# A change to a kernel

A Trainium2 kernel in raw Bass. Each change is traced through the code before it is run; then its result is given, and at the end why.

## The inputs

From the reference program:

~~~python
D_MODEL = 1024
BATCH = 1
SEQ = 1024
DEPTH = 2
QBLOCK = 128
WINDOW = 128
EPS = 1e-6
ROPE_THETA = 10000.0
MLA_HEADS = D_MODEL // 128
MLA_Q_RANK = D_MODEL // 4
MLA_KV_RANK = D_MODEL // 8
MLA_NOPE = 64
MLA_ROPE = 32
MLA_V = 64
SWA_HEADS = D_MODEL // 128
SWA_KV_HEADS = SWA_HEADS // 4
SWA_HEAD_DIM = 64
FOX_HEADS = D_MODEL // 64
FOX_HEAD_DIM = 64
FOX_WIDTH = FOX_HEADS * FOX_HEAD_DIM
FORGET_BIAS_INIT = 2.0
EVEN_WIDTH = MLA_HEADS * MLA_V + SWA_HEADS * SWA_HEAD_DIM
EVEN_SPLITS = (MLA_Q_RANK, MLA_KV_RANK, MLA_ROPE, SWA_HEADS * SWA_HEAD_DIM,
               SWA_KV_HEADS * SWA_HEAD_DIM, SWA_KV_HEADS * SWA_HEAD_DIM, EVEN_WIDTH)
ODD_SPLITS = (FOX_WIDTH, FOX_WIDTH, FOX_WIDTH, FOX_HEADS, FOX_WIDTH)
N_EVEN = (DEPTH + 1) // 2
N_ODD = DEPTH // 2
DEPTH_2 = 1
MIX_WIDTH = D_MODEL
MLSTM_WIDTH = D_MODEL // 2
MLSTM_HEADS = 4
MLSTM_HEAD_DIM = MLSTM_WIDTH // MLSTM_HEADS
CHUNK = 64
CONV_WIDTH = 4
POOL_WIDTH = MIX_WIDTH - MLSTM_WIDTH
MEM_LEN = 256
def setup_inputs(seed=0):
    out = dict(first_inputs(seed))
    for name, value in second_inputs(seed + 1).items():
        if name != "x":
            out[name + "_2"] = value
    return out
def setup_inputs(seed=0):
    import zlib
    import numpy as np
    out = dict(_drawn_inputs(seed))
    spreads = {}
    factors = {'e_g_in': 3.056,
     'e_g_q_a': 8.0,
     'e_g_kv_a': 8.0,
     'e_sinks': 36.514,
     'b_i_2': 64.0,
     'head_norm_g_2': 4.912,
     'router_bias_2': 2.912,
     'ln_moe_b_2': 2.853,
     'o_g_in': 8.0,
     'o_b_f': 5.364,
     'pool_scale_2': 3.677}
    for name, (base, spread) in spreads.items():
        noise = np.random.default_rng([zlib.crc32(name.encode()), seed]).standard_normal(out[name].shape)
        drawn = base * np.exp(spread * noise) if base else spread * noise
        out[name] = __import__('jax').numpy.asarray(drawn.astype(out[name].dtype))
    for name, factor in factors.items():
        out[name] = (out[name] * factor).astype(out[name].dtype)
    return out
~~~

## The kernel

This version passes the check below. Parts that the changes do not touch are left out, as marked.

~~~python
from contextlib import ExitStack
import concourse.bass as bass
from concourse import mybir
F32 = mybir.dt.float32
BF16 = mybir.dt.bfloat16
I32 = mybir.dt.int32
U32 = mybir.dt.uint32
ALU = mybir.AluOpType
ACT = mybir.ActivationFunctionType
AXX = mybir.AxisListType.X
MUL, ADD, SUB, MAX, MIN = ALU.mult, ALU.add, ALU.subtract, ALU.max, ALU.min
S = 1024
D = 1024
# ... lines 14 to 42 left out
KW = 256
class Event:
    def __init__(self, sem, base=0):
        self.sem, self.base, self.n = sem, base, 0
# ... lines 47 to 60 left out
    def wait_ge(self, event, value):
        if value > self.seen.get(id(event), 0):
            self.eng.wait_ge(event.sem, event.base + value)
            self.seen[id(event)] = value
class Chain:
    def __init__(self, eng, sem):
        self.eng, self.sem, self.n = eng, sem, 0
# ... lines 68 to 72 left out
def program(nc, x, positions, e_g_in, e_w_in, e_g_q_a, e_w_q_up, e_g_kv_a, e_w_kv_up, e_sinks, e_w_out,
# ... lines 74 to 78 left out
    with ctx:
# ... lines 80 to 86 left out
        identn = ctx.enter_context(nc.sbuf_tensor("identn", [128, 128], BF16))
# ... lines 88 to 103 left out
        HT = area(32 * KW).rearrange("p (k s) -> p k s", k=8)
        OT = area(32 * KW).rearrange("p (k s) -> p k s", k=8)
        WR = [area(16 * KW) for _ in range(4)]
        X0 = top[0]
        XB = [area(4 * KW) for _ in range(3)]
# ... lines 109 to 115 left out
        def bank(b, n=1):
            return PS[:, 512 * b:512 * (b + n)]
        def cols(buf, t):
            return buf[:, :, 128 * t:128 * t + 128]
        def tiled(buf, k):
            return buf.rearrange("p (k c) -> p k c", k=k)
# ... lines 122 to 127 left out
        def mm(o, a, b, start, stop):
            return pe.matmul(o, a, b, start=start, stop=stop)
# ... lines 130 to 141 left out
        wqk, wkv = tiled(w1[:, 0:1536], 2), w1[:, 1536:2560]
        w_g1 = tiled(weights("gates of mla", 2, 1), 8)
# ... lines 144 to 148 left out
        fw = [tiled(weights(f"fox {p}", (1, 3)[p % 2], 4), 8) for p in range(8)]
# ... lines 150 to 161 left out
        V = Waits(vec)
        C = Waits(act)
        P = Waits(pe)
        G = Waits(pool)
        Y = Waits(sync)
# ... lines 167 to 200 left out
        CQT, CKVT, KPT = OT[:, 6:8, :], w1[:, 3072:4096], OT[0:32, 4, :]
        snk = stats(8)
        ent = [stats(4) for _ in range(3)]
        an2 = [stats(8) for _ in range(3)]
# ... lines 205 to 216 left out
        def sp_entry():
# ... lines 218 to 230 left out
            for a in range(2):
                sync.dma_start(wkv[:, 512 * a:512 * a + 512].rearrange("p (h c) -> p h c", h=8),
                               up[a]).then_inc(d_w[1].sem, 16)
            load_k(w_g1, wi[:, 1184:1696], d_w[2])
# ... lines 235 to 291 left out
        def pe_entry():
            P.wait_ge(d_c, 16)
            P.wait_ge(const_done, 3)
            for i in range(NT + 2):
# ... lines 296 to 300 left out
                if 1 <= i <= NT:
# ... lines 302 to 307 left out
                    for k in range(NK):
                        m = mm(bank(6 + t % 2)[:, 0:416], HT[:, k, 128 * t:128 * t + 128], wA[:, k, :], k == 0, k == 7)
# ... lines 310 to 323 left out
        def act_entry():
# ... lines 325 to 327 left out
            for i in range(NT + 2):
# ... lines 329 to 336 left out
                if i < NT:
                    C.wait_ge(x_turned, 2 * i + 1)
                    act.activation(HT[:, 0:4, 128 * i:128 * i + 128], tiled(bank(4), 4), ACT.Copy).then_inc(ht_a.sem, 1)
# ... lines 340 to 347 left out
        def dve_entry():
# ... lines 349 to 353 left out
            for i in range(NT + 3):
# ... lines 355 to 363 left out
                if i < NT:
                    V.wait_ge(x_turned, 2 * i + 2)
                    vec.tensor_copy(HT[:, 4:8, 128 * i:128 * i + 128], tiled(bank(5), 4)).then_inc(ht_v.sem, 1)
                if i >= 3:
# ... lines 368 to 371 left out
                    vec.tensor_copy(CKVT[:, 128 * t:128 * t + 128], tb[:, 256:384])
# ... lines 373 to 389 left out
                    s = ent[(i + 1) % 3]
                    G.wait_ge(eps_done, i + 2)
                    root(s[:, 2:3], s[:, 1:2]).then_inc(pow_done.sem, 1)
                if i >= 2:
                    s = an2[(i - 2) % 3]
                    G.wait_ge(lat_eps, i - 1)
                    root(s[:, 4:6], s[:, 2:4]).then_inc(lat_root.sem, 1)
        QT8 = tiled(scr(0, 8192), 8)
        KA = [scr(32 + 4 * i, 1024) for i in range(4)]
        QTOK = [scr(48, 1024), scr(52, 1024)]
        q_proj, v_out, q_roped = event("q_projected"), event("q_and_v_out"), event("q_roped")
        q_turned, qt_a, qt_v = event("q_turned"), event("q_turned_by_act"), event("q_turned_by_dve")
        kpe_done = event("k_rope_copied")
        for e in (q_proj, v_out, q_roped, qt_a, qt_v):
            e.block(NT)
        q_turned.block(2 * NT)
        kpe_done.block(4)
        queries_over = over(v_out, qt_a, qt_v, kpe_done, q_turned)
        def pe_queries():
            meet(P, entry_over)
            landed(P, "up")
            for i in range(NT + 1):
                if i < NT:
                    P.wait_ge(v_out, i - 1)
                    sb, gb = bank(2 * (i % 2), 2), bank(6 + i % 2)
                    for n in range(2):
                        for k in range(2):
                            mm(sb[:, 512 * n:512 * n + 384], CQT[:, k, 128 * i:128 * i + 128],
                               wqk[:, k, 384 * n:384 * n + 384], k == 0, k == 1)
# ... lines 419 to 426 stand in the diff
                    P.wait_ge(qt_a, t)
                    P.wait_ge(qt_v, t)
                    for half in range(2):
                        tb = bank(4 + half)
                        for j in range(4):
                            h = 4 * half + j
                            m = tr(tb[0:96, 128 * j:128 * j + 128], QTOK[t % 2][:, 96 * h:96 * h + 96])
                        m.then_inc(q_turned.sem, 1)
        def act_queries():
            meet(C, entry_over)
            for i in range(NT + 1):
                if i < NT:
                    C.wait_ge(q_proj, i + 1)
                    C.wait_ge(q_turned, 2 * i - 2)
                    sb, gb, qt = bank(2 * (i % 2), 2), bank(6 + i % 2), QTOK[i % 2]
                    for n in range(2):
                        act.activation(qt[:, 384 * n:384 * n + 384], sb[:, 512 * n:512 * n + 384], ACT.Copy, scale=MSC)
                    act.activation(VM[:, i, :], gb, ACT.Copy, scale=0.5).then_inc(v_out.sem, 1)
                if i >= 1:
                    t = i - 1
                    C.wait_ge(q_turned, 2 * t + 1)
                    act.activation(QT8[0:96, 0:4, 128 * t:128 * t + 128], tiled(bank(4)[0:96, :], 4),
                                   ACT.Copy).then_inc(qt_a.sem, 1)
        def dve_queries():
            meet(V, entry_over)
            for i in range(NT + 1):
                if i < NT:
                    V.wait_ge(v_out, i + 1)
                    q3 = tiled(QTOK[i % 2][:, 0:768], 8)[:, :, 64:96]
# ... lines 456 to 472 left out
        at8 = [stats(8) for _ in range(6)]
        s_done, mx_done, ex_done = event("scores"), event("row_max"), event("exponentials")
        p_turned, pt_a, pt_v = event("weights_turned"), event("turned_weights_by_act"), event("turned_weights_by_dve")
        pv_done, gr_done, og_done = event("weighted_values"), event("gates_by_sums"), event("gated")
        f_pe, f_a, gate_done = event("filler_projected"), event("filler_out"), event("gate_ready")
        class Pairs:
            def __init__(self, pairs, units, gates, weights, turned_weights, gates_by_sums, gates_turned):
# ... lines 480 to 483 left out
                self.pv, self.og, self.gr = pv_done.block(2 * pairs), og_done.block(2 * pairs), gr_done.block(self.n)
# ... lines 485 to 494 left out
                self.f, self.fa = f_pe.block(units * pairs), f_a.block(units * pairs)
                self.g = gate_done.block(gates * pairs)
# ... lines 497 to 522 left out
        def turned_out(st, eng, i, h):
            t, m = i % 8, i % 4
            for c in range(1 + t // 4):
                key = ("p", i, h, c)
                if st.by_act(key) == (eng is C):
# ... lines 528 to 531 left out
        def pe_pairs(st, scores, values, filler):
            for s in range(st.n + 2):
                if s < st.n:
                    scores(s)
                if s >= 2 and (s - 2) % 4 == 3:
                    g = (s - 2) // 4
                    p, last = g // 2, 4 * (g % 2) + 3
                    P.wait_ge(og_done, st.og + g)
# ... lines 540 to 560 left out
        def act_pairs(st, exponentials, filler):
            for s in range(st.n + 1):
                if s < st.n:
                    exponentials(s)
                if s >= 1:
                    for dst, src in turned_out(st, C, s - 1, 0):
                        act.activation(dst, src, ACT.Copy).then_inc(pt_a.sem, 1)
                filler(s)
                if s >= 1:
                    for dst, src in turned_out(st, C, s - 1, 1):
                        act.activation(dst, src, ACT.Copy).then_inc(pt_a.sem, 1)
                    if s % 4 == 0 and st.by_act(("o", s // 4 - 1)):
                        st.turned(C, ("o", s // 4 - 1))
                        C.wait_ge(og_done, st.og + s // 4 - 1)
                        act.activation(st.GRT, bank(5), ACT.Copy).then_inc(pt_a.sem, 1)
        def dve_pairs(st, largest, gate, gate_ready, filler):
            for s in range(st.n + 2):
                if s < st.n:
                    largest(s)
                if 1 <= s <= st.n:
# ... lines 581 to 584 left out
                    V.wait_ge(gate_done, gate_ready(p, t))
                    if i >= 4:
                        st.turned(V, ("o", i // 4 - 1))
                    vs.done()
                    vec.tensor_tensor(tiled(st.GR[:, i % 4, :], 2), tiled(gate(p, t), 2),
                                      a8[:, 4:6].rearrange("p (h c) -> p h c", c=1).to_broadcast([128, 2, 64]),
                                      MUL).then_inc(gr_done.sem, 1)
                if s >= 2 and (s - 2) % 4 == 3:
                    g = (s - 2) // 4
                    V.wait_ge(pv_done, st.pv + g + 1)
                    st.emptied(V, ("o", g))
                    vec.tensor_tensor(OT[:, g // 2, 512 * (g % 2):512 * (g % 2) + 512], bank(6), st.GRT, MUL).then_inc(og_done.sem, 1)
                if 1 <= s <= st.n:
                    for h in range(2):
                        for dst, src in turned_out(st, V, s - 1, h):
                            vec.tensor_copy(dst, src).then_inc(pt_v.sem, 1)
                    if s % 4 == 0 and not st.by_act(("o", s // 4 - 1)):
                        st.turned(V, ("o", s // 4 - 1))
                        V.wait_ge(og_done, st.og + s // 4 - 1)
                        vec.tensor_copy(st.GRT, bank(4)).then_inc(pt_v.sem, 1)
                filler(s)
        OG = [stats(128) for _ in range(2)]
        GE = [XB[2][:, 0:256], XB[2][:, 256:512]]
        def act_gate(src, u, free):
            C.wait_ge(gate_done, free)
            act.activation(GE[u % 2][:, 0:128], src, ACT.Tanh, scale=0.5).then_inc(f_a.sem, 1)
        def dve_gate(dst, src, u, f):
            V.wait_ge(f_a, f)
            vec.scalar_tensor_tensor(dst, GE[u % 2][:, 0:128], 1.0, src, ADD, MUL).then_inc(gate_done.sem, 1)
        GT = [tiled(XB[0], 8), tiled(XB[1], 8)]
        PM = [scr(48, 1024), scr(52, 1024), scr(56, 1024)]
# ... lines 616 to 660 stand in the diff
                    m = act.activation(KA[2 * (q % 2) + h][0:64, 512 * n:512 * n + 512], zb[64 * h:64 * h + 64, :], ACT.Copy)
                m.then_inc(f_a.sem, 1)
# ... lines 663 to 683 stand in the diff
                for b in range(0, n, 512):
                    w = min(512, n - b)
                    mm(sc[:, b:b + w], QT8[0:96, 2 * p + h, 128 * t:128 * t + 128], KA[2 * (p % 2) + h][0:96, b:b + w], True,
# ... lines 687 to 697 stand in the diff
            for h in range(2):
                C.wait_ge(mx_done, mla.mx + 2 * s + h + 1)
                if 2 * s + h >= 3:
                    i, h_ = divmod(2 * s + h - 3, 2)
                    mla.turned(C, ("p", i, h_, i % 8 // 4))
                act.activation(mla.weights(s, h)[:, 0:n], bank(2 * h, 2)[:, 0:n], ACT.Exp, bias=a8[:, h:h + 1],
# ... lines 704 to 711 stand in the diff
            for h in range(2):
                V.wait_ge(s_done, mla.s + 2 * s + h + 1)
# ... lines 714 to 721 stand in the diff
        QS = [scr(12, 1024), scr(16, 1024)]
        SW = [scr(20 + 2 * i, 512) for i in range(4)]
        PW = [scr(28 + 2 * i, 512) for i in range(4)]
        DM = CST[:, C_DM:C_DM + 256]
        sw_added, sw_max, sw_exp = event("window_masked"), event("window_max"), event("window_exponentials")
        sw_turned, sw_out, sw_pv, sw_gated = event("window_turned"), event("window_turned_out"), event("window_values"), event("window_gated")
        ws_done = event("window_scores")
        for e in (sw_added, sw_max, sw_exp, sw_pv, sw_gated, ws_done):
            e.block(32)
        sw_turned.block(64)
        sw_out.block(64)
        swa_f, swa_fa, swa_g = f_pe.block(50), f_a.block(50), gate_done.block(32)
        swa_over = over(sw_gated, sw_out, f_a, gate_done, sw_turned, sw_pv)
        def pe_swa_filler(u, b, free):
            P.wait_ge(f_a, swa_fa + free)
            q, j = (u - 10) // 10, u % 10
            if free > 10:
                P.wait_ge(gate_done, swa_g + 8 * ((free - 10) // 10) + max((free - 10) % 10 - 2, 0))
            if u < 2:
                for k in range(NK):
                    m = mm(bank(b), w_skv[:, k, 0:128], HT[:, k, 512 * u:512 * u + 512], k == 0, k == 7)
            elif u < 10:
                t = u - 2
                for k in range(NK):
                    m = mm(bank(b)[:, 0:128], HT[:, k, 128 * t:128 * t + 128], w_skv[:, k, 128:256], k == 0, k == 7)
            elif j < 2:
                landed(P, "queries of swa")
                for k in range(NK):
                    m = mm(bank(b), w_sq[:, k, 128 * q:128 * q + 128], HT[:, k, 512 * j:512 * j + 512], k == 0, k == 7)
            else:
                t = j - 2
                landed(P, "gates of swa")
                for k in range(NK):
                    m = mm(bank(b)[:, 0:128], HT[:, k, 128 * t:128 * t + 128], w_g2[:, k, 128 * q:128 * q + 128], k == 0, k == 7)
            m.then_inc(f_pe.sem, 1)
        def act_swa_filler(u, b):
            C.wait_ge(f_pe, swa_f + u + 1)
            q, j = (u - 10) // 10, u % 10
            if u < 2:
# ... lines 761 to 764 left out
                m.then_inc(f_a.sem, 1)
            elif u < 10:
                act.activation(VS[:, u - 2, :], bank(b)[:, 0:128], ACT.Copy, scale=0.5).then_inc(f_a.sem, 1)
            elif j < 2:
                C.wait_ge(ws_done, 8 * (q - 1))
                act.activation(QS[q % 2][:, 512 * j:512 * j + 512], bank(b), ACT.Copy, scale=0.125).then_inc(f_a.sem, 1)
# ... lines 771 to 773 left out
        def dve_swa_filler(u, b):
            q, j = (u - 10) // 10, u % 10
            if u >= 10 and j >= 2:
                V.wait_ge(sw_gated, 8 * (q - 1))
                dve_gate(GT[q % 2][:, j - 2, :], bank(b)[:, 0:128], 8 * q + j - 2, swa_fa + u + 1)
# ... lines 779 to 789 left out
        def pe_swa():
# ... lines 791 to 794 left out
            for s in range(32 + 3):
                if s < 32:
# ... lines 797 to 801 left out
                    P.wait_ge(f_a, swa_fa + 10 + 10 * p + 2)
# ... lines 803 to 818 left out
                if 2 <= s <= 33:
# ... lines 820 to 824 left out
                    P.wait_ge(gate_done, swa_g + 8)
# ... lines 826 to 869 left out
        def dve_swa():
# ... lines 871 to 873 left out
            for s in range(32 + 2):
# ... lines 875 to 900 left out
                if s >= 2:
# ... lines 902 to 905 left out
                    V.wait_ge(gate_done, swa_g + 8 * p + t + 1)
# ... lines 907 to 909 left out
                    for h in range(2):
                        m = vec.scalar_tensor_tensor(OG[i % 2][:, 64 * h:64 * h + 64], bank(6)[:, 64 * h:64 * h + 64],
                                                     a8[:, 6 + h:7 + h], GT[p % 2][:, t, 64 * h:64 * h + 64], MUL, MUL)
# ... lines 913 to 915 left out
        def sp_window():
            wi = e_w_in[0]
            Y.wait_ge(f_pe, swa_f)
            load_k(w_skv, wi[:, 928:1184], d_w[1])
            load_k(w_g2, wi[:, 1696:2208], d_w[2])
            Y.wait_ge(pv_done, mla.pv + 8)
            load_k(w_sq, wi[:, 416:928], d_w[0])
            load_k(w_o1[0], e_w_out[0][:, 0:512], d_w[3])
            Y.wait_ge(f_pe, swa_f + 50)
# ... lines 925 to 939 left out
        def pe_out(st, w, names, before, more=None, ahead=None):
# ... lines 941 to 943 left out
            for i in range(NT + 2):
# ... lines 945 to 951 left out
                elif i == NT and ahead is not None:
# ... lines 953 to 958 left out
                if i >= 2 and more is not None:
# ... lines 960 to 962 left out
        def act_turned(st, t):
            C.wait_ge(x_turned, st.turn + 2 * t + 1)
            act.activation(HT[:, 0:4, 128 * t:128 * t + 128], tiled(bank(4), 4), ACT.Copy).then_inc(ht_a.sem, 1)
        def dve_turned(st, t):
            V.wait_ge(x_turned, st.turn + 2 * t + 2)
            vec.tensor_copy(HT[:, 4:8, 128 * t:128 * t + 128], tiled(bank(5), 4)).then_inc(ht_v.sem, 1)
        def act_out_rms(st, before, stored):
            meet(C, before)
            for i in range(NT + 1):
                if i < NT:
                    C.wait_ge(res_done, st.res + i + 1)
                    C.wait_ge(x_turned, st.turn + 2 * i - 2)
                    if stored is not None and i >= 2:
# ... lines 976 to 1027 left out
        PF = [scr(48, 1024), scr(52, 1024), XB[0], XB[1]]
        LC, NLC = XB[0], XB[1]
        bfc = stats(1)
        d_wf, d_bf = event("forget_weights_landed"), event("forget_bias_landed")
        wf_zero = event("gate_weights_zeroed")
        d_aug = [event(f"decay_rows_landed_{i}") for i in range(4)]
        ff_proj, ff_biased, ff_exp, decay_done = event("forget_projected"), event("forget_biased"), event("forget_exp"), event("decay_summed")
        for d in d_aug[0:2]:
            d.block(32 * 4)
        d_decays = d_aug[2]
        d_decays.block(16)
        d_aug[3].block(0)
        fox = Pairs(8, 8, 4, lambda i, h: PF[2 * (i % 2) + h], [tiled(WR[0], 8), tiled(WR[2], 8)], tiled(scr(56, 512), 4), scr(58, 512))
        fox_over = over(og_done, pt_a, pt_v, f_a, gate_done, p_turned, pv_done)
        def load_fox(p):
            wo_ = o_w_in[0]
            for j, at in enumerate((0, 1024, 2048, 3088)):
                load_k(fw[p][:, :, 128 * j:128 * j + 128], wo_[:, at + 128 * p:at + 128 * p + 128], d_w[(1, 3)[p % 2]])
        def load_decays(p):
            for h in range(2):
                load(NB[p % 2][:, h, :], row(decays[2 * p + h]), d_aug[p % 2])
        def sp_fox_first():
            load(WF[:, :, 0:16], o_w_in[0][:, 3072:3088].rearrange("(k p) c -> p k c", p=128), d_wf)
            load(bfc[0:16, :], o_b_f[0].rearrange("(p a) -> p a", a=1), d_bf)
            load_fox(0)
        def sp_fox():
            Y.wait_ge(proj_done, out1.proj + NT)
            load_fox(1)
            Y.wait_ge(decay_done, 2)
            sync.dma_start(decays, LC[0:16, :]).then_inc(d_decays.sem, 16)
            Y.wait_ge(d_decays, 16)
# ... lines 1059 to 1065 stand in the diff
                    Y.wait_ge(mx_done, fox.mx + 16 * p)
                    load_decays(p + 1)
# ... lines 1068 to 1076 stand in the diff
            m.then_inc(ff_proj.sem, 1)
        def pe_fox_ahead():
            P.wait_ge(ht_a, out1.a + 4)
# ... lines 1080 to 1090 stand in the diff
                for half in range(2):
                    t = 2 * (j - 4) + half
                    for k in range(NK):
# ... lines 1094 to 1105 stand in the diff
            else:
                t, z3 = 2 * (j - 4), tiled(zb, 2)
                C.wait_ge(pv_done, fox.pv + 2 * (q - 1))
# ... lines 1109 to 1125 stand in the diff
                for h in range(2):
                    mm(bank(2 * h, 2)[:, b:b + w], QF[p % 2][64 * h:64 * h + 64, 128 * t:128 * t + 128],
                       KF[p % 2][64 * h:64 * h + 64, b:b + w], True, b + w != n)
# ... lines 1129 to 1151 stand in the diff
                C.wait_ge(mx_done, fox.mx + 2 * s + h + 1)
                w = fox.weights(s, h)[:, 0:n]
                act.activation(w, w, ACT.Exp, bias=a8[:, h:h + 1], scale=-1.0, accum_out=a8[:, 2 + h:3 + h]).then_inc(ex_done.sem, 1)
        def act_fox():
            meet(C, out1_over)
            C.wait_ge(ff_biased, 3)
# ... lines 1158 to 1168 stand in the diff
            for h in range(2):
                V.wait_ge(s_done, fox.s + 2 * s + h + 1)
                if s >= 2:
                    fox.turned(V, ("p", s - 2, h, (s - 2) % 8 // 4))
                vec.tensor_tensor_reduce(fox.weights(s, h)[:, 0:n], NB[p % 2][:, h, 0:n], bank(2 * h, 2)[:, 0:n], 1.0, BIG,
                                         ADD, MIN, a8[:, h:h + 1]).then_inc(mx_done.sem, 1)
        def dve_fox():
            meet(V, out1_over)
            stored_all(V)
            V.wait_ge(d_bf, 16)
            for n in range(2):
                V.wait_ge(ff_proj, n + 1)
                vec.tensor_scalar(LC[0:16, 512 * n:512 * n + 512], bank(6 + n)[0:16, :], bfc[0:16, :], None,
                                  ADD).then_inc(ff_biased.sem, 1)
            V.wait_ge(ff_biased, 2)
            lf, e, zz = LC[0:16, :], NLC[0:16, :], XB[2][0:16, :]
            vec.scalar_tensor_tensor(e, lf, -1.0, lf, MUL, MAX).then_inc(ff_biased.sem, 1)
            vs(vec.memset(zz, 1.0))
            V.wait_ge(ff_exp, 1)
            vs(vec.scalar_tensor_tensor(lf, lf, 0.0, e, MIN, SUB))
# ... lines 1189 to 1199 stand in the diff
        s_out2 = [d.block(16 * 4) for d in d_sn]
        x2_stored = over(*d_sn)
        out2_over = over(res_done, xn_done, ht_a, ht_v, x_turned, proj_done)
        def sp_out2():
            meet(Y, fox_over)
            stored_all(Y)
            load(GN_O, row(g_final), d_g)
            for t in range(3):
                load_tile(x1, t, out2)
            sp_mixer_first()
            for t in range(NT):
                Y.wait_ge(xn_done, out2.xn + t + 1)
                sync.dma_start(x2[128 * t:128 * t + 128, :], XN[t % 2]).then_inc(d_sn[t % 2].sem, 16)
                if t + 3 < NT:
                    load_tile(x1, t + 3, out2)
        f_v = event("filler_out_by_dve")
        class Units:
            def __init__(self, order):
                self.order = order
                self.of = {}
                n = {"a": 0, "v": 0}
                for i, (key, eng) in enumerate(order):
                    self.of[key] = (i, eng, n[eng])
                    n[eng] += 1
                self.p, self.a, self.v = f_pe.block(len(order)), f_a.block(n["a"]), f_v.block(n["v"])
            def bank(self, key):
                return bank(6 + self.of[key][0] % 2)
            def free(self, key):
                i = self.of[key][0]
# ... lines 1229 to 1231 left out
            def emptied(self, eng, key):
                _, by, n = self.of[key]
                if by == "a":
                    eng.wait_ge(f_a, self.a + n + 1)
                else:
                    eng.wait_ge(f_v, self.v + n + 1)
            def made(self, eng, key):
                eng.wait_ge(f_pe, self.p + self.of[key][0] + 1)
        XW = A[:, X0:X0 + 12 * KW]
        CV = [(OT[:, 4, :], OT[:, 5, :]), (scr(4.5, 1024), scr(8.5, 1024))]
# ... lines 1242 to 1252 left out
        NUM = [XW[:, 2080 + 160 * i:2240 + 160 * i] for i in range(5)]
# ... lines 1254 to 1286 left out
        for s in sorted(POOLS):
            for piece in POOLS[s]:
                if piece[0] == "u":
                    order.append((piece, "a"))
# ... lines 1291 to 1295 left out
        mix_over = over(f_pe, f_a, f_v, hn_out, hn_turned, z_done, num_read, em_done)
# ... lines 1297 to 1328 left out
        def pe_mix_qk(h, w, n):
            landed(P, f"mix {h}")
            zb = mix.free(("qk"[w], h, n))
            for k in range(NK):
                m = mm(zb, mw[h][:, k, 128 * w:128 * w + 128], HT[:, k, 512 * n:512 * n + 512], k == 0, k == 7)
            m.then_inc(f_pe.sem, 1)
        def pe_mix_vo(h, t):
            zb = mix.free(("vo", h, t))
            for k in range(NK):
                m = mm(zb[:, 0:256], HT[:, k, 128 * t:128 * t + 128], mw[h][:, k, 256:512], k == 0, k == 7)
            m.then_inc(f_pe.sem, 1)
        def pe_mix_wb(h):
            P.wait_ge(gate_step, 7)
            for n in range(2):
                mm(mix.free(("wb", h, n)), SEL[0:4, 128 * h:128 * h + 128], T1[0:4, 512 * n:512 * n + 512], True,
                   True).then_inc(f_pe.sem, 1)
# ... lines 1345 to 1368 left out
        def act_mix_qk(h, w, n):
            zb = zb_of(h, w)
            C.wait_ge(conv_done, (w, 2 - 2 * w)[h] if h < 2 else 2 * h - 1 + w)
            mix.made(C, ("qk"[w], h, n))
            act.activation(zb[:, 3 + 512 * n:515 + 512 * n], mix.bank(("qk"[w], h, n)), ACT.Copy).then_inc(f_a.sem, 1)
        def act_mix_vo(h, t):
# ... lines 1375 to 1377 left out
            zb = mix.bank(("vo", h, t))
            act.activation(VO[h % 2][:, t, 0:128], zb[:, 0:128], ACT.Copy)
            act.activation(VO[h % 2][:, t, 130:258], zb[:, 128:256], ACT.Tanh, scale=0.5).then_inc(f_a.sem, 1)
# ... lines 1381 to 1390 left out
        def dve_conv(h, w, taps):
# ... lines 1392 to 1394 left out
            cv, ch, zb = CV[h % 2][w], 4 * w + h, zb_of(h, w)
            for j in taps:
                if j == 0:
                    vs(vec.tensor_scalar(cv, zb[:, 0:1024], CW[:, ch, 0:1], None, MUL))
                    continue
                vs.done()
                m = vec.scalar_tensor_tensor(cv, zb[:, j:j + 1024], CW[:, ch, j:j + 1], cv, MUL, ADD)
# ... lines 1402 to 1421 left out
        def dve_mix_prepare(h, j):
            if j == 2:
                dve_conv(h, 0, range(4))
            elif j == 4:
                dve_mix_silu(h, 0)
                dve_conv(h, 1, range(2))
            elif j == 5:
                dve_conv(h, 1, range(2, 4))
                dve_mix_wb(h)
            elif j == 6:
                dve_mix_silu(h, 1)
            elif j == 7:
                for half in range(2):
                    dve_mix_kt(h, half)
        def pe_mix_gates(n):
            gb = mix.free(("ig", n))
            for k in range(NK):
                m = mm(gb[0:36, :], WF[:, k, :], HT[:, k, 512 * n:512 * n + 512], k == 0, k == 7)
            m.then_inc(f_pe.sem, 1)
# ... lines 1441 to 1445 left out
        def pe_mix_gates_2():
# ... lines 1447 to 1452 left out
            mm(mix.free("so")[:, 0:32], ones_r[:, 0:128], SO4[0:4, :], True, True).then_inc(f_pe.sem, 1)
# ... lines 1454 to 1527 left out
        def pe_mixer():
# ... lines 1529 to 1542 left out
            for s in range(32 + 3):
# ... lines 1544 to 1550 left out
                if 1 <= s <= 32:
                    i = s - 1
                    h, t = i // 8, i % 8
                    zb = bank(2 + i % 2)
# ... lines 1555 to 1559 left out
                    mm(zb[:, 0:129], EM[i % 4], VO[h % 2][:, t, 0:129], True, True)
                    m = mm(zb[:, 129:258], KTM[h % 2][:, t, :], VO[h % 2][:, t, 0:129], True, True)
                    if t:
                        P.wait_ge(cs_done, i)
                        m = mm(zb[:, 258:387], CV[h % 2][0][:, 128 * t:128 * t + 128], CS[:, 0:129], True, True)
# ... lines 1565 to 1610 left out
        def dve_chunk(i):
            h, t = i // 8, i % 8
            zb, num, s = bank(2 + i % 2), NUM[i % 5][:, 0:132], NUM[i % 5][:, 136:152]
            V.wait_ge(z_done, i + 1)
            V.wait_ge(cs_done, i)
            if t == 0:
                vec.tensor_copy(CS[:, 0:129], zb[:, 129:258]).then_inc(cs_done.sem, 1)
                vec.tensor_copy(num[:, 0:129], zb[:, 0:129]).then_inc(num_read.sem, 1)
            else:
                vec.scalar_tensor_tensor(CS[:, 0:129], CS[:, 0:129], SOb[:, i:i + 1], zb[:, 129:258], MUL,
                                         ADD).then_inc(cs_done.sem, 1)
                vs(vec.tensor_scalar(num[:, 0:129], zb[:, 258:387], GC[:, t, 32 + h:33 + h], 0.25 * SCALE_M, MUL, MUL))
                vs.done()
                vec.tensor_tensor(num[:, 0:129], num[:, 0:129], zb[:, 0:129], ADD).then_inc(num_read.sem, 1)
# ... lines 1625 to 1687 left out
        def pe_pools(s):
            for piece in POOLS.get(s, ()):
                g = piece[1]
                if piece[0] == "u":
# ... lines 1692 to 1694 left out
                    for k in range(NK):
                        m = mm(ub, w_pin[:, k, 128 * g:128 * g + 128], HT[:, k, 512 * n:512 * n + 512], k == 0, k == 7)
                    m.then_inc(f_pe.sem, 1)
                else:
                    landed(P, "pool mix")
                    P.wait_ge(pool_in, 4 - g)
                    for n in range(2):
                        mm(mix.free(("pm", g, n)), w_pmix[:, g, :], UM[g % 2][:, 512 * n:512 * n + 512], True,
                           True).then_inc(f_pe.sem, 1)
        def act_pools(s):
            for piece in POOLS.get(s, ()):
                if piece[0] == "u":
# ... lines 1707 to 1712 left out
                    act.activation(UP[1 - g % 2][:, 512 * n:512 * n + 512], mix.bank(piece), ACT.Copy).then_inc(f_a.sem, 1)
                else:
                    g = piece[1]
                    C.wait_ge(z_done, 24)
                    for n in range(2):
                        mix.made(C, ("pm", g, n))
                        act.activation(OT[:, 4 + g, 512 * n:512 * n + 512], mix.bank(("pm", g, n)), ACT.Identity,
                                       scale=PSC[:, g:g + 1]).then_inc(f_a.sem, 1)
# ... lines 1721 to 1741 left out
        lnst = [stats(18) for _ in range(3)]
# ... lines 1743 to 1750 left out
        def dve_out_ln(st, before, xb, gains, stored, per=16):
# ... lines 1752 to 1774 left out
        def act_out_ln(st, before, ahead=None):
            meet(C, before)
            for t in range(NT):
                if t == NT - 1 and ahead is not None:
# ... lines 1779 to 1817 left out
        ent8 = [stats(12) for _ in range(3)]
# ... lines 1819 to 1847 left out
        def pe_cross_keys(j, c):
# ... lines 1849 to 1852 left out
            m.then_inc(f_pe.sem, 1)
# ... lines 1854 to 1863 left out
        def pe_cross():
# ... lines 1865 to 1869 left out
            for j in range(2):
                landed(P, f"memory {2 + j}")
                for t in range(2):
# ... lines 1873 to 1875 left out
                    m.then_inc(f_pe.sem, 1)
            for j in range(2):
                landed(P, f"cross {j}")
                for c in range(4):
                    for n in range(2):
                        qb = xu.free(("q", j, c, n))
                        for k in range(NK):
                            m = mm(qb, wq[j][:, k, 128 * c:128 * c + 128], HT[:, k, 512 * n:512 * n + 512], k == 0, k == 7)
                        m.then_inc(f_pe.sem, 1)
# ... lines 1885 to 1929 left out
        def act_cross():
            meet(C, out3_over)
            for j in range(2):
                for c in range(4):
                    xu.made(C, ("k", j, c))
                    act.activation(KX[:, 4 * j + c, :], xu.bank(("k", j, c))[:, 0:256], ACT.Copy).then_inc(f_a.sem, 1)
            for j in range(2):
                for c in range(4):
                    for n in range(2):
                        xu.made(C, ("q", j, c, n))
                        act.activation(OT[:, 4 * j + c, 512 * n:512 * n + 512], xu.bank(("q", j, c, n)), ACT.Copy,
                                       scale=1.0 / 16.0).then_inc(f_a.sem, 1)
# ... lines 1942 to 2034 left out
        def pe_route(t):
            P.wait_ge(d_r, 48)
            for k in range(NK):
                m = mm(bank(6)[:, 16 * t:16 * t + 16], HT[:, k, 128 * t:128 * t + 128], RW[:, k, :], k == 0, k == 7)
# ... lines 2039 to 2045 left out
        M1, N1, M2, N2, TT = [rt(32) for _ in range(5)]
# ... lines 2047 to 2052 left out
        SIDE, KIND = rt(16), rt(32)
# ... lines 2054 to 2078 left out
        def dve_route():
# ... lines 2080 to 2134 left out
            kind = KIND.rearrange("p (a s c b) -> p a s c b", a=2, s=2, b=2)
            vs(vec.tensor_scalar(kind[:, :, 1, :, 0], kind[:, :, 1, :, 0], 128.0, None, ADD))
            vs(vec.tensor_scalar(kind[:, :, :, :, 1], kind[:, :, :, :, 1], 256.0, None, ADD))
# ... lines 2138 to 2398 left out
        HS = [scr(40 + 2 * i, 512) for i in range(2)]
# ... lines 2400 to 2415 left out
        def pe_all():
            for e in range(16):
                wb, wd = tiled(WR[e % 2], 8), tiled(WD[e % 2], 2)
                P.wait_ge(fb_w[e % 2], 48 * (e // 2 + 1))
                for t in range(NT):
# ... lines 2421 to 2425 left out
                    for k in range(NK):
                        m = mm(bank(6 + i % 2), HT[:, k, 128 * t:128 * t + 128], wb[:, k, :], k == 0, k == 7)
# ... lines 2428 to 2449 left out
        def dve_all():
            V.wait_ge(d_put, 384)
            V.wait_ge(fb_x4, 16)
            for i in range(128):
                e, t = i // 8, i % 8
                hs, zb = HS[i % 2], bank(6 + i % 2)
# ... lines 2456 to 2460 left out
                vf(vec.scalar_tensor_tensor(hs[:, 0:256], hs[:, 256:512], gw3[:, t, e:e + 1], zb[:, 0:256], MUL, MUL))
                vf.done()
                vec.tensor_tensor(hs[:, 0:256], hs[:, 0:256], zb[:, 256:512], MUL).then_inc(fb_h.sem, 1)
# ... lines 2464 to 2620 left out
def kernel(**inputs):
# ... lines 2622 to 2627 left out
    for name in _INS:
        a = _np.ascontiguousarray(inputs[name])
        arrays[f"in_{name}_dram"] = a
        args.append(nc.dram_tensor(f"in_{name}_dram", a.shape, _mybir.dt.from_np(a.dtype), kind="ExternalInput").ap())
    a = constants()
    arrays["in_tables_dram"] = a
    args.append(nc.dram_tensor("in_tables_dram", a.shape, _mybir.dt.from_np(a.dtype), kind="ExternalInput").ap())
    args.append(nc.dram_tensor("out_0_dram", (1, S, D), F32, kind="ExternalOutput").ap())
# ... lines 2636 to 2638 left out
~~~

## The check

Each version is built for the chip and then run in the instruction-level simulator with its race detector on. The run must end, and the outputs must be finite and agree with the reference within bounds. A version can fail by a data race, a semaphore race, a deadlock, NaN or inf, wrong values, a read of memory that it has not written, or a refusal by the build. The simulator fills memory that was never written with NaN and refuses most reads of bytes that still belong to an earlier tile.

## Change 1, to the kernel above

~~~diff
--- before.py
+++ after.py
@@ -419,8 +419,8 @@
                     mm(gb, CKVT[:, 128 * i:128 * i + 128], wkv[:, 512:1024], True, True).then_inc(q_proj.sem, 1)
                 if i == NT:
                     P.wait_ge(v_out, NT)
-                    for j in range(4):
-                        pe_mla_first(j)
+                    for u in range(4):
+                        pe_mla_unit(u)
                 if i >= 1:
                     t = i - 1
                     P.wait_ge(q_roped, t + 1)
@@ -616,45 +616,47 @@
         mla = Pairs(4, 10, 8, lambda i, h: PM[(2 * i + h) % 3], [tiled(WR[0], 8), tiled(A[:, 12288:16384], 8)],
                     tiled(XB[2][:, 512:1024], 4), w1[:, 2560:3072])
         mla_over = over(og_done, pt_a, pt_v, f_a, gate_done, p_turned, pv_done)
+        MLA_FIRST = [("g", 0, 0), ("g", 0, 1), ("k", 0, 0), ("g", 0, 2)]
+        MLA_STEPS = [[] for _ in range(32)]
+        for q in range(4):
+            MLA_STEPS[8 * q].append(("k", q, 1))
+            if q < 3:
+                MLA_STEPS[8 * q + 6].append(("k", q + 1, 0))
+            for t in range(8):
+                if q or t > 2:
+                    MLA_STEPS[8 * q + t].append(("g", q, t))
+        MLA_UNITS = MLA_FIRST + [u for step in MLA_STEPS for u in step]
         MLA_BANKS = (6, 7, 0, 1)
-        MLA_UNITS = [("g", 0), ("g", 1), ("k", 0), ("g", 2), ("k", 1)] + [("g", t) for t in range(3, 8)]
-        MLA_STEPS = ((0,), (1,), (2, 3), (4, 5), (6,), (7,), (8,), (9,))
-        def mla_bank(q, u):
-            if q == 0:
-                return bank(MLA_BANKS[u % 4])
+        def mla_bank(u):
+            if u < 4:
+                return bank(MLA_BANKS[u])
             return bank(6 if MLA_UNITS[u][0] == "k" else 7)
         def mla_gates(u):
-            return len([x for x in MLA_UNITS[:max(u, 0)] if x[0] == "g"])
-        def pe_mla_unit(q, u):
-            kind, n = MLA_UNITS[u]
+            return len([x for x in MLA_UNITS[:u] if x[0] == "g"])
+        def mla_steps(s):
+            return [MLA_UNITS.index(x) for x in MLA_STEPS[s]] if s < 32 else []
+        def pe_mla_unit(u):
+            kind, q, n = MLA_UNITS[u]
             if kind == "k":
-                m = mm(mla_bank(q, u), wkv[:, 128 * q:128 * q + 128], CKVT[:, 512 * n:512 * n + 512], True, True)
+                m = mm(mla_bank(u), wkv[:, 128 * q:128 * q + 128], CKVT[:, 512 * n:512 * n + 512], True, True)
             else:
                 landed(P, "gates of mla")
                 for k in range(NK):
-                    m = mm(mla_bank(q, u)[:, 0:128], HT[:, k, 128 * n:128 * n + 128], w_g1[:, k, 128 * q:128 * q + 128],
+                    m = mm(mla_bank(u)[:, 0:128], HT[:, k, 128 * n:128 * n + 128], w_g1[:, k, 128 * q:128 * q + 128],
                            k == 0, k == 7)
             m.then_inc(f_pe.sem, 1)
-        def pe_mla_first(u):
-            P.wait_ge(f_a, mla.fa + u - 3)
-            P.wait_ge(gate_done, mla.g + mla_gates(u - 3))
-            pe_mla_unit(0, u)
         def pe_mla_filler(s):
-            q = s // 8 + 1
-            if q > 3:
-                return
-            for u in MLA_STEPS[s % 8]:
-                if MLA_UNITS[u][0] == "k":
-                    P.wait_ge(f_a, mla.fa + 10 * q + u)
-                    P.wait_ge(og_done, mla.og + 2 * (q - 1))
-                else:
-                    P.wait_ge(f_a, mla.fa + 10 * q + (u - 1 if u in (3, 5) else u))
-                    P.wait_ge(gate_done, mla.g + 8 * q + mla_gates(u))
-                pe_mla_unit(q, u)
-        def act_mla_unit(q, u):
-            C.wait_ge(f_pe, mla.f + 10 * q + u + 1)
-            zb = mla_bank(q, u)
-            kind, n = MLA_UNITS[u]
+            for u in mla_steps(s):
+                kind, q, n = MLA_UNITS[u]
+                P.wait_ge(f_a, mla.fa + u)
+                P.wait_ge(gate_done, mla.g + mla_gates(u))
+                if kind == "k":
+                    P.wait_ge(og_done, mla.og + max(s - 1, 0) // 4)
+                pe_mla_unit(u)
+        def act_mla_unit(u):
+            C.wait_ge(f_pe, mla.f + u + 1)
+            zb = mla_bank(u)
+            kind, q, n = MLA_UNITS[u]
             if kind == "k":
                 C.wait_ge(s_done, mla.s + 16 * (q - 1))
                 for h in range(2):
@@ -663,21 +665,19 @@
             else:
                 act_gate(zb[:, 0:128], 8 * q + n, mla.g + 8 * q + n - 1)
         def act_mla_filler(s):
-            if s < 24:
-                for u in MLA_STEPS[s % 8]:
-                    act_mla_unit(s // 8 + 1, u)
-        def dve_mla_unit(q, u):
-            kind, n = MLA_UNITS[u]
+            for u in mla_steps(s):
+                act_mla_unit(u)
+        def dve_mla_unit(u):
+            kind, q, n = MLA_UNITS[u]
             if kind == "g":
-                dve_gate(GT[q % 2][:, n, :], mla_bank(q, u)[:, 0:128], 8 * q + n, mla.fa + 10 * q + u + 1)
+                dve_gate(GT[q % 2][:, n, :], mla_bank(u)[:, 0:128], 8 * q + n, mla.fa + u + 1)
         def dve_mla_filler(s):
-            if s < 24:
-                for u in MLA_STEPS[s % 8]:
-                    dve_mla_unit(s // 8 + 1, u)
+            for u in mla_steps(s):
+                dve_mla_unit(u)
         def pe_mla_scores(s):
             p, t = s // 8, s % 8
             n = 128 * (t + 1)
-            P.wait_ge(f_a, mla.fa + 10 * p + 5)
+            P.wait_ge(f_a, mla.fa + MLA_UNITS.index(("k", p, t // 4)) + 1)
             for h in range(2):
                 P.wait_ge(ex_done, mla.ex + 2 * s - 1 + h)
                 sc = bank(2 * h, 2)
@@ -687,11 +687,9 @@
                        b + w != n)
                 mm(sc[:, n - 128:n], identb[:, :], maskq[:, :], False, True).then_inc(s_done.sem, 1)
         def pe_mla():
-            for u in range(4, 10):
-                pe_mla_first(u)
             meet(P, queries_over)
-            P.wait_ge(f_a, mla.fa + 9)
-            P.wait_ge(gate_done, mla.g + 7)
+            P.wait_ge(f_a, mla.fa + 4)
+            P.wait_ge(gate_done, mla.g + 3)
             pe_pairs(mla, pe_mla_scores, lambda p, h, b: VM[:, b, 64 * (2 * p + h):64 * (2 * p + h) + 64], pe_mla_filler)
         def act_mla_exponentials(s):
             n, a8 = 128 * (s % 8 + 1), at8[s % 6]
@@ -704,8 +702,8 @@
                                accum_out=a8[:, 2 + h:3 + h]).then_inc(ex_done.sem, 1)
         def act_mla():
             meet(C, queries_over)
-            for u in range(10):
-                act_mla_unit(0, u)
+            for u in range(4):
+                act_mla_unit(u)
             act_pairs(mla, act_mla_exponentials, act_mla_filler)
         def dve_mla_largest(s):
             n, a8 = 128 * (s % 8 + 1), at8[s % 6]
@@ -714,8 +712,8 @@
                 vec.tensor_reduce(a8[:, h:h + 1], bank(2 * h, 2)[:, 0:n], AXX, MAX, negate=True).then_inc(mx_done.sem, 1)
         def dve_mla():
             meet(V, queries_over)
-            for u in range(10):
-                dve_mla_unit(0, u)
+            for u in range(4):
+                dve_mla_unit(u)
             dve_pairs(mla, dve_mla_largest, lambda p, t: GT[p % 2][:, t, :], lambda p, t: mla.g + 8 * p + t + 1, dve_mla_filler)
         KS = [scr(0, 1024), scr(4, 1024)]
         VS = tiled(scr(8, 1024), 8)
@@ -1059,7 +1057,7 @@
             load_decays(0)
             load_decays(1)
             for p in range(8):
-                Y.wait_ge(f_pe, fox.f + 8 * (p + 1))
+                Y.wait_ge(f_pe, fox.f + FOX_UNITS.index((p, 7)) + 1)
                 if p + 2 < 8:
                     load_fox(p + 2)
                 if 1 <= p < 7:
@@ -1068,9 +1066,20 @@
                 if p == 6:
                     load_k(w_o2[1], o_w_out[0][:, 512:1024], d_w[1])
             load_k(w_o2[0], o_w_out[0][:, 0:512], d_w[3])
+        FOX_UNITS = [(0, j) for j in range(4)]
+        for s in range(64):
+            if s % 2 == 0:
+                FOX_UNITS.append((s // 8, 4 + s % 8 // 2))
+            elif s < 56:
+                FOX_UNITS.append((s // 8 + 1, s % 8 // 2))
         FOX_BANKS = (0, 1, 6, 7)
-        def fox_bank(q, j):
-            return bank(7) if q else bank(FOX_BANKS[j % 4])
+        def fox_step(s):
+            u = s + 4 if s < 56 else 60 + (s - 56) // 2 if s < 64 and s % 2 == 0 else None
+            return u
+        def fox_bank(u):
+            return bank(7) if u >= 4 else bank(FOX_BANKS[u])
+        def fox_gates(u):
+            return len([x for x in FOX_UNITS[:u] if x[1] >= 4])
         def pe_forget(n):
             for k in range(NK):
                 m = mm(bank(6 + n)[0:16, :], WF[:, k, 0:16], HT[:, k, 512 * n:512 * n + 512], k == 0, k == 7)
@@ -1080,11 +1089,12 @@
             P.wait_ge(ht_v, out1.v + 4)
             P.wait_ge(d_wf, 16)
             pe_forget(0)
-        def pe_fox_unit(q, j):
+        def pe_fox_unit(u):
+            q, j = FOX_UNITS[u]
             landed(P, f"fox {q}")
-            zb = fox_bank(q, j)
+            zb = fox_bank(u)
             if j < 4:
-                w, n = j // 2, j % 2
+                w, n = j % 2, j // 2
                 for k in range(NK):
                     m = mm(zb, fw[q][:, k, 128 * w:128 * w + 128], HT[:, k, 512 * n:512 * n + 512], k == 0, k == 7)
             else:
@@ -1094,12 +1104,12 @@
                         m = mm(zb[:, 256 * half:256 * half + 256], HT[:, k, 128 * t:128 * t + 128], fw[q][:, k, 256:512],
                                k == 0, k == 7)
             m.then_inc(f_pe.sem, 1)
-        def act_fox_unit(q, j):
-            u = 8 * q + j
+        def act_fox_unit(u):
+            q, j = FOX_UNITS[u]
             C.wait_ge(f_pe, fox.f + u + 1)
-            zb = fox_bank(q, j)
+            zb = fox_bank(u)
             if j < 4:
-                w, n = j // 2, j % 2
+                w, n = j % 2, j // 2
                 C.wait_ge(s_done, fox.s + 16 * (q - 1))
                 act.activation((QF, KF)[w][q % 2][:, 512 * n:512 * n + 512], zb, ACT.Copy,
                                scale=(-0.125, 1.0)[w]).then_inc(f_a.sem, 1)
@@ -1109,17 +1119,18 @@
                 act.activation(VG[q % 2][:, t:t + 2, 0:128], z3[:, :, 0:128], ACT.Copy, scale=0.5)
                 C.wait_ge(gate_done, fox.g + 4 * q + j - 5)
                 act.activation(tiled(GE[j % 2], 2), z3[:, :, 128:256], ACT.Tanh, scale=0.5).then_inc(f_a.sem, 1)
-        def dve_fox_unit(q, j):
+        def dve_fox_unit(u):
+            q, j = FOX_UNITS[u]
             if j >= 4:
                 t = 2 * (j - 4)
-                V.wait_ge(f_a, fox.fa + 8 * q + j + 1)
+                V.wait_ge(f_a, fox.fa + u + 1)
                 V.wait_ge(p_turned, fox.t + 26 * (q - 1))
                 vec.scalar_tensor_tensor(VG[q % 2][:, t:t + 2, 128:256], tiled(GE[j % 2], 2), 1.0,
-                                         tiled(fox_bank(q, j), 2)[:, :, 128:256], ADD, MUL).then_inc(gate_done.sem, 1)
+                                         tiled(fox_bank(u), 2)[:, :, 128:256], ADD, MUL).then_inc(gate_done.sem, 1)
         def pe_fox_scores(s):
             p, t = s // 8, s % 8
             n = 128 * (t + 1)
-            P.wait_ge(f_a, fox.fa + 8 * p + 4)
+            P.wait_ge(f_a, fox.fa + FOX_UNITS.index((p, 1 + 2 * (t // 4))) + 1)
             P.wait_ge(mx_done, fox.mx + 2 * s)
             for b in range(0, n, 512):
                 w = min(512, n - b)
@@ -1129,23 +1140,28 @@
             for h in range(2):
                 mm(bank(2 * h, 2)[:, n - 128:n], identn[:, :], maskq[:, :], False, True).then_inc(s_done.sem, 1)
         def pe_fox_filler(s):
-            if s < 56:
-                q, j = s // 8 + 1, s % 8
-                P.wait_ge(f_a, fox.fa + s + 8)
-                P.wait_ge(gate_done, fox.g + 4 * q + max(j - 4, 0))
-                pe_fox_unit(q, j)
+            u = fox_step(s)
+            if u is not None:
+                P.wait_ge(f_a, fox.fa + u)
+                P.wait_ge(gate_done, fox.g + fox_gates(u))
+                pe_fox_unit(u)
         def pe_fox():
             meet(P, out1_over)
             pe_forget(1)
-            for j in range(8):
-                if j >= 2:
-                    P.wait_ge(ff_biased, min(j - 1, 2))
-                P.wait_ge(f_a, fox.fa + j - 3)
-                P.wait_ge(gate_done, fox.g + j - 7)
-                pe_fox_unit(0, j)
-            P.wait_ge(f_a, fox.fa + 8)
-            P.wait_ge(gate_done, fox.g + 3)
+            for u in range(4):
+                if u >= 2:
+                    P.wait_ge(ff_biased, u - 1)
+                pe_fox_unit(u)
+            P.wait_ge(decay_done, 2)
             pe_pairs(fox, pe_fox_scores, lambda p, h, b: VG[p % 2][:, b, 64 * h:64 * h + 64], pe_fox_filler)
+        def act_fox_filler(s):
+            u = fox_step(s)
+            if u is not None:
+                act_fox_unit(u)
+        def dve_fox_filler(s):
+            u = fox_step(s)
+            if u is not None:
+                dve_fox_unit(u)
         def act_fox_exponentials(s):
             n, a8 = 128 * (s % 8 + 1), at8[s % 6]
             for h in range(2):
@@ -1158,11 +1174,10 @@
             cs(act.activation(NLC[0:16, :], NLC[0:16, :], ACT.Exp, scale=-1.0))
             cs.done()
             act.activation(NLC[0:16, :], NLC[0:16, :], ACT.Ln, bias=1.0).then_inc(ff_exp.sem, 1)
-            for j in range(8):
-                if j == 4:
-                    C.wait_ge(decay_done, 2)
-                act_fox_unit(0, j)
-            act_pairs(fox, act_fox_exponentials, lambda s: act_fox_unit(s // 8 + 1, s % 8) if s < 56 else None)
+            for u in range(4):
+                act_fox_unit(u)
+            C.wait_ge(decay_done, 2)
+            act_pairs(fox, act_fox_exponentials, act_fox_filler)
         def dve_fox_largest(s):
             p, n, a8 = s // 8, 128 * (s % 8 + 1), at8[s % 6]
             V.wait_ge(d_aug[p % 2], 32 * (p // 2 + 1))
@@ -1189,11 +1204,9 @@
             vs.done()
             vec.tensor_tensor_scan(lf, zz, lf, 0.0, MUL, ADD).then_inc(decay_done.sem, 1)
             vec.tensor_scalar(identn[:, :], identb[:, :], -1.0, None, MUL).then_inc(decay_done.sem, 1)
-            for j in range(8):
-                dve_fox_unit(0, j)
             vec.memset(WF[:, :, :], 0.0).then_inc(wf_zero.sem, 1)
             dve_pairs(fox, dve_fox_largest, lambda p, t: VG[p % 2][:, t, 128:256], lambda p, t: fox.g + 4 * p + t // 2 + 1,
-                      lambda s: dve_fox_unit(s // 8 + 1, s % 8) if s < 56 else None)
+                      dve_fox_filler)
         out2 = Step(True)
         g_out2 = d_g.block(16)
         x_out2 = x_block()
~~~

### Trace

1. The hunks in order.
 - `pe_queries`: four head units, now issued through `pe_mla_unit`.
 - MLA tables: a flat 40-unit order, head banks 6, 7, 0, 1, then k in bank 6 and g in bank 7. Waits on `f_a`, `gate_done` and `og_done` change.
 - MLA `act`/`dve` fillers and scores: indexed by the flat unit.
 - `pe_mla`, `act_mla`, `dve_mla`: four head units instead of ten.
 - `sp_fox`: the weight reload waits on the index of (p, 7).
 - Fox tables: 64 units, head banks 0, 1, 6, 7, then bank 7.
 - Fox units: Q and K order becomes `w, n = j % 2, j // 2`.
 - Fox fillers and heads: ACT's `decay_done` wait moves, PE gets one of its own, and `WF` is zeroed after the scan.

2. Do the MLA counts match the blocks? The head is g00, g01, k00, g02. The steps add k(q,1) four times, k(q+1,0) three times and g 29 times. That makes 40 units, 32 of them gates. `Pairs(4, 10, 8)` reserves 40 and 32. Gates stay in order 8q+n, so the `gate_done` values in `act_gate` and `dve_pairs` keep their meaning.

3. Does the MLA head reuse banks safely? Units 0..3 go to banks 6, 7, 0, 1 after `P.wait_ge(v_out, NT)`, the same four as before. Before scores, PE waits `mla.fa + 4` and `mla.g + 3`, so all four are read. Unit 4 (k01, bank 6) at step 0 waits `f_a` 4 and gates 3, so g00 is gone. Unit 5 (g03, bank 7) at step 3 waits `f_a` 5 and gates 3, so g01 is gone.

4. Is each key written before its score? `scores(s)` waits on the index of (k, p, t//4) plus 1. s=0 needs k00, index 2, so `f_a` 3. s=4 needs k01, filled at step 0. s=8 needs k10, filled at step 6; s=12 needs k11 from step 8. For t<4, n is at most 512, so only half 0 is read. For the overwrite of `KA`, ACT waits `s_done` 16(q-1), which is every score of pair q-2, the last user of that parity.

5. Does bank 6 collide between k units and weighted values? Values of group g are issued at s = 4g+5, as `(s - 2) % 4 == 3` says. A k unit at s waits `og_done` of max(s-1,0)//4. s=6 gives 1, the one group issued at 5. s=8 gives 1. s=14 gives 3 (groups of 5, 9, 13). s=22 gives 5, and s=24 gives 5. Each equals the groups issued so far.

6. The reverse direction: values at s=9 follow k11 at s=8. Step 8 is [k11, g10], because k is appended first, and g10 waits `f_a >= mla.fa + u`, which includes k11. Steps 6, 14, 16, 22 and 24 have the same form. k01 at step 0 is covered by g03 at step 3, before the values at s=5. Bank 6 is ordered both ways.

7. That same-step wait is new: the old code used `u - 1` for units 3 and 5. Can it deadlock? PE in filler(6) waits for ACT's filler(6). ACT first runs `exponentials(6)`, whose h=1 waits for the turning of (5, 0), then `turned_out(C, 5, 0)`. If PE turns (5, 0) before its filler, the chain ends; DVE's `largest(6)` needs only trip 5 and `s_done` of trip 6. The PE order is in lines 540 to 560, which are left out. ACT's printed order, turned h=0, filler, turned h=1, fits a PE that turns h=0 first. No printed line shows a cycle.

8. Are gates ready? DVE at trip s multiplies i = s-1 after its own filler(s-1) made g of i, or, for g00, g01 and g02, after the head made it. Step 31 makes g37, used at trip 32. The PE gate wait asks only for gates of earlier steps. ACT's `gate_done` value is two gates back. `GT[q % 2]` was last read two pairs earlier on DVE.

9. At the MLA end, g37 is now as late as s=31 in bank 7. SWA fillers wait `swa_fa + free`, covering ACT. The DVE read precedes the gate product of i=31, which group 7's turning and values depend on, so it is done before PE leaves the pairs. `sp_window` waits `f_pe, swa_f`, all 40 units, before overwriting weights.

10. Fox counts: 4 head units, 32 even-step units and 28 odd-step units make 64. `fox_step`: s=0 gives 4, which is (0,4); s=1 gives 5, (1,0); s=55 gives 59; s=56, 58, 60, 62 give 60..63; s=64 gives None. These match list positions.

11. Fox keys: with `w = j % 2`, j 0 and 1 are Q and K of half 0. Scores wait on (p, 1 + 2*(t//4)); s=0 waits 2 and s=4 waits 4. (1,0) to (1,3) run at s=1, 3, 5, 7, before s=8. Bank 7 reuse waits `f_a` u and all earlier gates; the distance to ACT is one step, as before.

12. Fox values: group 0 at s=5 reads tiles 0..3 of units s=0 and s=2; the filler at s=3 waits for the latter's `f_a`. The last group, s=65, needs unit 63 from s=62, with no later filler. Is that copy ordered? DVE's gate of unit 63 waits `f_a` 64, the products of i=62 and 63 wait that gate, and the turned gates for group 15 come from those products. The values wait on them, so the ACT copy is ordered transitively. `VG[q % 2]` overwrite waits `pv_done` 2(q-1).

13. Fox head: bank 6 and bank 7 held the forget projection; u=2 waits `ff_biased` 1 and u=3 waits 2, as before. `GE` shares `XB[2]` with `zz`; ACT waits `decay_done` 2 before any Tanh. PE waits it before using `identn`. DVE's scan needs ACT's `ff_exp`, issued before the units, so no cycle. `WF` is zeroed after `ff_proj` 2 was seen.

14. Fox weights: (p,7) is the last unit of pair p, at s=8p+6. `load_fox(p+2)` follows it and is wanted at s=8p+9. Decay rows for p+1 follow `mx_done` 16p and are wanted at s=8p+8. Neither load waits on the work that needs it.

15. The forecast is a pass. The riskiest new access is the weighted values into bank 6 one step after k(q,1), closed by the following gate's `P.wait_ge(f_a, mla.fa + u)`. The remaining doubt is that same wait's place against the unprinted PE turning, where a cycle would be a deadlock.

Verdict before the run: it passes the check (chance of passing: 80 in 100).

### Result

The version passed the check. It also gave the right result on a Trainium2 chip.

## Why change 1 passed

A near version failed with a data race:

~~~text
RaceCondition: Single-core race (core 0)
READ(identn) without proper synchronization with prior op WRITE(identn) which is DVE instruction #782, but this READ is only synchronized with DVE instructions through #778.
Prior Instruction I-12909 : DVE TensorScalarPtr out=[dt.bfloat16@identn_set:[[128, 128], [1, 128]]] in=[dt.bfloat16@identb_set:[[128, 128], [1, 128]], -1] op0=AluOpType.mult reverse0=False op1=AluOpType.bypass reverse1=False apply_transpose=False is_tensor_scalar_addr=False is_scalar_tensor_tensor=False is_tensor_tensor_scan=False negate_second_output=False  update:S[decay_summed]++1
[cut]
~~~

From that version to this one:

~~~diff
--- before.py
+++ after.py
@@ -652,5 +652,5 @@
                 P.wait_ge(gate_done, mla.g + mla_gates(u))
                 if kind == "k":
-                    P.wait_ge(og_done, mla.og + s // 4 - (s % 4 < 2))
+                    P.wait_ge(og_done, mla.og + max(s - 1, 0) // 4)
                 pe_mla_unit(u)
         def act_mla_unit(u):
@@ -1153,4 +1153,5 @@
                     P.wait_ge(ff_biased, u - 1)
                 pe_fox_unit(u)
+            P.wait_ge(decay_done, 2)
             pe_pairs(fox, pe_fox_scores, lambda p, h, b: VG[p % 2][:, b, 64 * h:64 * h + 64], pe_fox_filler)
         def act_fox_filler(s):
~~~

The easiest thing to break was the fox head's ordering of `identn`. DVE writes it with `vec.tensor_scalar(identn[:, :], identb[:, :], -1.0, ...)`, whose increment is the second `decay_done`. PE reads it in every score as `identn[:, :], maskq[:, :]`. In the kernel before the change PE first waited `gate_done, fox.g + 3`. Those gates came from `dve_fox_unit(0, j)`, which DVE issued after the `identn` write. PE's wait `f_a, fox.fa + 8` covered the write too, because ACT waited `decay_done` 2 before its unit 4.

The change takes all gate units out of the head. At s=0 the scores then wait for `f_a` 2, which are ACT copies issued before ACT's own `decay_done` wait, and for `mx_done` plus 0. PE's `ff_biased` waits reach only 2. None of these covers the write, so `P.wait_ge(decay_done, 2)` before `pe_pairs` carries the order.

The near version lacks that line. Its message names the write of `identn`, DVE #782 with `update:S[decay_summed]++1`, against a read synchronised only through #778. The other differing line gives the same `og_done` count at steps 6, 8, 14, 16, 22 and 24 (1, 1, 3, 3, 5, 5). At step 0 it gives -1 against 0, neither of which waits. It therefore plays no part.

The deciding rule, that a cross-engine read needs a wait covering the write, comes from the message and from the Trainium skill's overview of independent engines.

The trace in hindsight. The forecast was right. Step 13 decided it with "PE waits it before using `identn`", which is exactly the line missing from the near version. It did not record that the old order came from the removed `gate_done` and `f_a` waits, and step 15 ranked the bank 6 access as riskiest, although the near version's race was on `identn`.

The 40 and 64 units, the 32 MLA gates, the `og_done` counts and the fox indices all recount correctly.

Step 7 rested on left-out PE lines. The passing run settles its deadlock doubt for the simulator, and the chip run gave the right result too.

To carry over. When work is moved out of a prologue, list what each removed wait also ordered through the producing engine's queue, such as a constant written before the removed units. Then find the wait that covers that write before its first reader on another engine.
